# A change to a kernel

A Trainium2 kernel in Tile. Each change is traced through the code before it is run; then its result is given, and at the end why.

## The inputs

From the reference program:

~~~python
D_MODEL = 2048
BATCH = 1
SEQ = 256
DEPTH = 1
GRID_W = 64
WIN_H = 8
WIN_W = 16
Q_BLOCK = 128
HEAD_DIM = 128
NA_WIDTH = D_MODEL // 2
NA_HEADS = NA_WIDTH // HEAD_DIM
SSM_WIDTH = D_MODEL // 4
SSM_CH = 16
SSM_GROUPS = SSM_WIDTH // SSM_CH
SSM_STATE = 64
MEM_WIDTH = D_MODEL // 4
MEM_HEADS = 4
MEM_HEAD_DIM = MEM_WIDTH // MEM_HEADS
N_MEM = 256
MIX_WIDTH = NA_WIDTH + SSM_WIDTH + MEM_WIDTH
IN_WIDTH = 3 * NA_WIDTH + SSM_WIDTH + MEM_WIDTH
D_FF = 4 * D_MODEL
EPS = 1e-6
DT_MIN = 1e-3
DT_MAX = 1e-1
LAM_RE_MAX = -1e-4
kernel_name = "hybrid_natten_s5_memory_block"
_first_inputs = setup_inputs
_narrow_inputs = setup_inputs
~~~

The reference program's inputs, by name, type and shape:

~~~text
x: float32 [1, 256, 2048]
mem: float32 [1, 256, 2048]
norm_mix_pre: float32 [1, 2048]
w_in: float32 [1, 2048, 4096]
na_rpb: float32 [1, 8, 15, 31]
ssm_lam_re: float32 [1, 2, 32, 64]
ssm_lam_im: float32 [1, 2, 32, 64]
ssm_log_dt: float32 [1, 2, 32]
ssm_b_re: float32 [1, 2, 32, 64, 16]
ssm_b_im: float32 [1, 2, 32, 64, 16]
ssm_c_re: float32 [1, 2, 32, 16, 64]
ssm_c_im: float32 [1, 2, 32, 16, 64]
ssm_d: float32 [1, 32, 16]
w_glu: float32 [1, 512, 512]
b_glu: float32 [1, 512]
mem_norm: float32 [1, 2048]
w_mem_kv: float32 [1, 2048, 1024]
out_norm_na: float32 [1, 1024]
out_norm_ssm: float32 [1, 512]
out_norm_mem: float32 [1, 512]
w_out: float32 [1, 2048, 2048]
norm_mix_post: float32 [1, 2048]
norm_mlp_pre: float32 [1, 2048]
w_ff1: float32 [1, 2048, 8192]
w_ff2: float32 [1, 8192, 2048]
norm_mlp_post: float32 [1, 2048]
~~~

## The kernel

This version passes the check below. Parts that the changes do not touch are left out, as marked.

~~~python
import math
from contextlib import ExitStack
import numpy as np
import concourse.bass as bass
import concourse.tile as tile
from concourse import mybir
from concourse._compat import with_exitstack
from concourse.masks import make_identity
F32 = mybir.dt.float32
F32R = mybir.dt.float32r
I32 = mybir.dt.int32
AF = mybir.ActivationFunctionType
ALU = mybir.AluOpType
AX = mybir.AxisListType
PSUM = bass.MemoryType.PSUM
S = 256
D = 2048
KT = D // 128
DFF = 4 * D
GRID_W = 64
WIN_H = 8
WIN_W = 16
NAH = 8
MEMH = 4
EPS = 1e-6
LAM_RE_MAX = -1e-4
NB = S // 4
LEV = 6
SCALE = 128 ** -0.5
MASKED = -3.0e38
CH = 8
G1 = 6
HALF = DFF // 2 // 128
LASTK = 12
MARGIN = 200.0
MARGIN1 = 1200.0
NORM_ACT = 0
SH_V = 1e9
SH_G = 500.0
BACK_V, BACK_G, BACK_A = 2600.0, 4000.0, 2200.0
WARM0, WARM1 = 7, 10
GLU_AT = 1
V_PRE, V_MEM, V_NA, V_SSM, V_MO, V_POST, V_MLP, V_BGLU, V_D, NV = 0, 16, 32, 40, 44, 48, 64, 80, 84, 88
def plan():
    p = []
    def k_outer(m, cols, rows=KT):
        for k in range(rows):
            p.extend((m, k, c) for c in cols)
    def out_outer(m, cols, ks):
        for c in cols:
            p.extend((m, k, c) for k in ks)
    k_outer("w_in", list(range(24, 28)) + list(range(28, 32)))
    k_outer("w_mem_kv", range(8), KT - 2)
    for cols in (range(4), range(4, 8)):
        for k in range(KT - 2, KT):
            p.extend(("w_mem_kv", k, c) for c in cols)
    for g in range(2):
        k_outer("w_in", range(16 + 4 * g, 20 + 4 * g))
# ... lines 59 to 78 left out
def stream(mats):
    p = plan()
    out = np.empty((len(p) // CH, 128, CH, 128), np.float32)
    flat = {n: w.reshape(w.shape[0] // 128, 128, w.shape[1] // 128, 128) for n, w in mats.items()}
    for i, (m, k, c) in enumerate(p):
        out[i // CH, :, i % CH, :] = flat[m][k, :, c, :]
    return out.reshape(len(p) // CH, 128, CH * 128)
@with_exitstack
def hybrid_kernel(ctx: ExitStack, tc: tile.TileContext, A: dict, out: bass.AP, dbg=None):
    nc = tc.nc
    ctx.enter_context(tc.manual_schedule())
    mult, add, sub = ALU.mult, ALU.add, ALU.subtract
    clk = dict(V=0.0, G=0.0, A=0.0, E=0.0)
    chain = [None, 0.0]
    def book(e, cost):
        t = max(clk[e], clk["E"])
        if chain[0] is not None and chain[0] != e:
            t = max(t, chain[1])
        clk[e] = t + cost
        if chain[0] is not None:
            chain[:] = [e, t + cost + MARGIN]
    class Engine:
        def __init__(self, e, raw):
            self.e, self.raw = e, raw
# ... lines 103 to 129 left out
    V, G, ACT, PE = (Engine(e, r) for e, r in zip("VGAE", (nc.vector, nc.gpsimd, nc.scalar, nc.tensor)))
    const = ctx.enter_context(tc.tile_pool(name="const", bufs=1))
    wpool = ctx.enter_context(tc.tile_pool(name="wpool", bufs=3))
    small = ctx.enter_context(tc.tile_pool(name="small", bufs=4))
    ps = ctx.enter_context(tc.tile_pool(name="ps", bufs=1, space=PSUM))
    def acc():
        return ps.tile([128, 512], F32, name="acc", tag="bank", bufs=6)
    def att():
        return ps.tile([128, 512], F32, name="att", tag="bank", bufs=6)
    def big():
        return ps.tile([128, 1024], F32, name="big", tag="big", bufs=1)
    def tt(eng, o, a, b, op):
        eng.tensor_tensor(o, a, b, op=op)
    def stt(o, a, s, b, op0, op1):
        V.scalar_tensor_tensor(o, a, s, b, op0=op0, op1=op1)
    def ts(o, a, s1, op0, s2=None, op1=None, eng=None):
        if op1 is None:
            (eng or V).tensor_scalar(o, a, s1, None, op0=op0)
        else:
            (eng or V).tensor_scalar(o, a, s1, s2, op0=op0, op1=op1)
    def act(o, i, f=AF.Copy, **kw):
        ACT.activation(o, i, f, **kw)
    def split(h, l, src, g):
        act(h, src, AF.Copy, scale=g)
        stt(l, src, g, h.bitcast(F32), mult, sub)
    BD2 = const.tile([128, 2, 7, 128], F32, name="BD2")
    V.memset(BD2.rearrange("p a b c -> p (a b c)"), 0.0)
    BD = BD2[:, 0]
    vecs = const.tile([128, NV], F32, name="vecs")
    nc.scalar.dma_start(vecs, A["vecs"])
    dummy = small.tile([128, 2], F32, name="dummy", bufs=1)
    act(dummy, BD[:, 0, 0:2], AF.Exp)
    lam = const.tile([128, 3, 32], F32, name="lam")
    nc.scalar.dma_start(lam, A["lam"])
    def keep_warm(p, n):
        for _ in range(n):
            PE.matmul(p[:, 0:128], BD[:, 0, :], BD[:, 1, :], start=True, stop=True, skip_group_check=True)
    keep_warm(acc(), WARM0)
    ident = const.tile([128, 128], F32, name="ident")
    make_identity(nc, ident)
    ones = const.tile([128, 2], F32, name="ones")
    G.memset(ones, 1.0)
    mhalf = const.tile([128, 2], F32, name="mhalf")
    G.memset(mhalf, -0.5)
    pmask = const.tile([128, 2], F32, name="pmask")
    V.tensor_reduce(pmask, ident.rearrange("p (a j c) -> p j a c", a=4, j=2), axis=AX.XY, op=add)
    def col(base, i=0):
        return vecs[:, base + i:base + i + 1]
    tasks = []
    BACK = dict(V=BACK_V, G=BACK_G, A=BACK_A)
    def spawn(gen, pri=1, uses="VA", after=None):
        i = sum(1 for t in tasks if t[0] <= pri)
        tasks.insert(i, [pri, gen, clk[after] + MARGIN + MARGIN1 if after else clk["E"], uses])
        return gen
    def live(gen):
        return any(t[1] is gen for t in tasks)
    def step(t):
        chain[:] = ["", clk["E"]]
        try:
            more = next(t[1])
            t[2] = clk["E"] if more or not chain[0] else chain[1] + (MARGIN1 if t[0] <= 1 else 0.0)
        except StopIteration:
            tasks[:] = [u for u in tasks if u is not t]
            more = False
        chain[0] = None
        return more
    def tick():
        for t in list(tasks):
            more = t[2] <= clk["E"]
            while more and all(clk[e] - clk["E"] < BACK[e] for e in t[3]):
                more = step(t)
    def drain(g):
        while live(g):
            me = next(t for t in tasks if t[1] is g)
            was = dict(clk)
            clk["E"] = max(clk["E"], me[2])
            step(me)
            if clk == was:
                for t in list(tasks):
                    if t is not me:
                        step(t)
                if clk == was:
                    clk["E"] += 500.0
    def after(ns):
        t = clk["E"] + ns
        while clk["E"] < t:
            yield
    def wait_for(g):
        while live(g):
            yield
    wsrc = A["w"]
    NCHUNK = wsrc.shape[0]
    AHEAD, PREF = 2, 3
# ... lines 223 to 233 left out
    def cuts(c):
        return [0, 256, 512, CH * 128] if c == 0 else [0, CH * 128]
    def w_dma(upto):
        while W.nd <= min(upto, NCHUNK - 1):
            c = W.nd
            for f in before_dma.pop(c, ()):
                f()
            W.raw[c] = wpool.tile([128, CH * 128], F32, name="wraw", tag="wraw", bufs=3)
            for a, b in zip(cuts(c), cuts(c)[1:]):
                nc.sync.dma_start(W.raw[c][:, a:b], wsrc[c][:, a:b])
            W.nd += 1
    def conv_high(c):
        w_dma(c)
        for f in before_conv.pop(c, ()):
            f()
        keep = LASTK // 2 if c >= NCHUNK - LASTK // 2 else 0
        W.con[c] = tuple((hold[0] if keep else wpool).tile([128, CH * 128], F32R, name=n, tag=n, bufs=keep or 3)
                         for n in ("wh", "wl"))
        if c:
            act(W.con[c][0], W.raw[c])
    def conv_low(c):
        h, l = W.con[c]
        r = W.raw.pop(c)
        for a, b in zip(cuts(c), cuts(c)[1:]):
            if c == 0:
                act(h[:, a:b], r[:, a:b])
            tt(V, l[:, a:b], r[:, a:b], h[:, a:b].bitcast(F32), sub)
        W.end[c] = max(clk["A"], clk["V"])
        w_dma(c + PREF)
    def w_conv(upto):
        while W.nv <= min(upto, NCHUNK - 1):
            conv_high(W.nv)
            conv_low(W.nv)
            W.nv += 1
# ... lines 268 to 283 left out
    def mm3(o, wh, wl, xh, xl, start, stop):
        PE.matmul(o, wh, xh, start=start, stop=False, skip_group_check=True)
        PE.matmul(o, wh, xl, start=False, stop=False, skip_group_check=True)
        PE.matmul(o, wl, xh, start=False, stop=stop, skip_group_check=True)
    def mm_tok(o, fh, fl, wh, wl, start, stop):
        PE.matmul(o, fh, wh, start=start, stop=False, skip_group_check=True)
        PE.matmul(o, fh, wl, start=False, stop=False, skip_group_check=True)
        PE.matmul(o, fl, wh, start=False, stop=stop, skip_group_check=True)
    def rms(srcs, inv, name, bank=att, bcast=True, root=None, copy=True):
        v = small.tile([128, 2], F32, name="rv", tag="rv")
# ... lines 294 to 303 left out
        r = const.tile([128, 2], F32, name="rs_" + name)
# ... lines 305 to 316 left out
        b = const.tile([128, 256], F32, name="rb_" + name, tag="rb", bufs=3)
# ... lines 318 to 320 left out
    def run(g):
        while True:
            try:
                next(g)
            except StopIteration as e:
                return e.value
    def rsqrt(r, v):
        h = small.tile([128, 2], I32, name="rh", tag="rh")
        y = small.tile([128, 2], F32, name="ry", tag="ry")
        t = small.tile([128, 2], F32, name="rt", tag="rt")
        ts(h, v.bitcast(I32), 1, ALU.logical_shift_right)
        ts(y.bitcast(I32), h, -1.0, mult, 1597463007.0, add)
        ts(v, v, 0.5, mult)
        for i in range(3):
            tt(V, t, y, y, mult)
            stt(t, t, 1.0 if i < 2 else -1.0, v, mult, mult)
            stt(r if i == 2 else y, t, -1.5 if i < 2 else 1.5, y, add, mult)
    def rsqrt_pool(r, v):
        n = v.shape[1]
        y = small.tile([128, 2], F32, name="ry", tag="ry")[:, 0:n]
        t = small.tile([128, 2], F32, name="rt", tag="rt")[:, 0:n]
        tt(G, y, v, mhalf[:, 0:n], ALU.pow)
        tt(V, t, y, y, mult)
        stt(t, t, -0.5, v, mult, mult)
        stt(r, t, 1.5, y, add, mult)
    A1 = ExitStack()
    A2 = ExitStack()
    a1 = A1.enter_context(tc.tile_pool(name="a1", bufs=1, side="left"))
    a2 = A2.enter_context(tc.tile_pool(name="a2", bufs=1, side="right"))
    xH = a1.tile([128, KT, 256], F32R, name="xH", tag="x16", bufs=2)
    xL = a1.tile([128, KT, 256], F32R, name="xL", tag="x16", bufs=2)
    xst, mst = {}, {}
    sums = {}
    def x_in(k0, k1):
        q = k0 // 8
        if q not in xst:
            xst[q] = a2.tile([128, 8, 256], F32, name="xst", tag="AB", bufs=2)
        nc.sync.dma_start(xst[q][:, k0 - 8 * q:k1 - 8 * q, :], A["xT"][:, k0:k1, :])
    def m_in(q):
        mst[q] = a1.tile([128, 4, 256], F32, name="mst", tag="xst", bufs=2)
        nc.sync.dma_start(mst[q], A["memT"][:, 4 * q:4 * q + 4, :])
    def sumsq(name, src, eng=None, **kw):
        if name not in sums:
            sums[name] = a1.tile([128, 256], F32, name="sum_" + name, tag="sums", bufs=2)
            act(sums[name], src, AF.Square, **kw)
            return
        q = a1.tile([128, 256], F32, name="sq", tag="sq", bufs=2)
        act(q, src, AF.Square, **kw)
        tt(G, sums[name], sums[name], q, add)
    def x_prep(k):
        src = xst[k // 8][:, k % 8, :]
        split(xH[:, k, :], xL[:, k, :], src, col(V_PRE, k))
    tokst, part = {}, {}
    TOK = D // 2
    def tok_in(name, i):
        tokst[name, i] = a1.tile([128, TOK], F32, name="tokst", tag="v", bufs=2)
        t, h = i // 2, i % 2
        nc.sync.dma_start(tokst[name, i], A[name][:, t, h * TOK:(h + 1) * TOK])
    def tok_sum(name, i):
        if name not in part:
            part[name] = small.tile([128, 2, 2], F32, name="part_" + name, bufs=1)
        t, h = i // 2, i % 2
        q = tokst.pop((name, i))
        act(q, q, AF.Square, accum_out=part[name][:, t, h:h + 1])
    memS = {}
    def m_prep(k):
        src = mst[k // 4][:, k % 4, :]
        m = a1.tile([128, 2, 256], F32R, name="memS", tag="asb", bufs=4)
        memS[k] = m
        split(m[:, 0, :], m[:, 1, :], src, col(V_MEM, k))
    def at(table, c, f, *a):
        table.setdefault(c, []).append(lambda: f(*a))
# ... lines 393 to 407 left out
    def t32(name):
        return const.tile([128, 32], F32, name=name)
    lr, th, lbr, lbi, cfr, cfi = (t32(n) for n in ("lr", "th", "lbr", "lbi", "cfr", "cfi"))
    pw = a2.tile([128, LEV, 3, 32], F32, name="pw")
    def s32(name):
        return small.tile([128, 32], F32, name=name, tag=name, bufs=1)
    def gs(o, a, s1, op0, s2, op1):
        lam_ops.append(lambda: ts(o, a, s1, op0, s2, op1, eng=G))
    def gt(o, a, b, op):
        lam_ops.append(lambda: tt(G, o, a, b, op))
    def horner(p, x, cs):
        gs(p, x, cs[0], mult, cs[1], add)
        for c in cs[2:]:
            gt(p, p, x, mult)
            gs(p, p, c, add, 1.0, mult)
    def nearest(k, x, f):
        gs(k, x, f, mult, 12582912.0, add)
        gs(k, k, -12582912.0, add, 1.0, mult)
    def minus(r, x, k, parts, t):
        for i, c in enumerate(parts):
            gs(t, k, -c, mult, 0.0, add)
            gt(r, x if i == 0 else r, t, add)
    def exp32(o, x):
        t, n, r = s32("t"), s32("k"), s32("r")
        ni = small.tile([128, 32], I32, name="eni", tag="eni", bufs=1)
        gs(o, x, 88.0, ALU.min, -87.0, ALU.max)
        nearest(n, o, 1.4426950408889634)
        minus(r, o, n, (0.693359375, -2.12194440054690583e-4), t)
        gs(ni, n, 127.0, add, 8388608.0, mult)
        horner(t, r, [1.0 / math.factorial(i) for i in range(7, 0, -1)] + [1.0])
        gt(o, t, ni.bitcast(F32), mult)
    lam_ops = []
    def lam_list():
        LR, LI, LD = lam[:, 0, :], lam[:, 1, :], lam[:, 2, :]
# ... lines 442 to 467 left out
        gt(t, sn, k, mult)
        gt(c, c, t, sub)
        gt(s, sn, y, mult)
        gt(t, cs, k, mult)
        gt(s, s, t, add)
        gt(lbr, mag, c, mult)
        gt(lbi, mag, s, mult)
        den, a, b = k, q, sn
        gt(den, lr, lr, mult)
        gt(t, LI, LI, mult)
        gt(den, den, t, add)
        lam_ops.append(lambda: V.reciprocal(den, den))
        gs(r, lbr, -1.0, add, 1.0, mult)
        gt(a, r, lr, mult)
        gt(b, lbi, LI, mult)
        gt(a, a, b, add)
        gt(cfr, a, den, mult)
        gt(a, lbi, lr, mult)
        gt(b, r, LI, mult)
        gt(a, a, b, sub)
        gt(cfi, a, den, mult)
        lam_ops.append(lambda: lam_done.append(1))
        pc, psn = lbr, lbi
        for l in range(-1, LEV):
            a, b = (cs, sn) if l < 0 else (pw[:, l, 2, :], pw[:, l, 1, :])
            gt(t, psn, psn, mult)
            gt(a, pc, pc, mult)
            gt(a, a, t, sub)
            gt(b, pc, psn, mult)
            gt(b, b, b, add)
            if l >= 0:
                gs(pw[:, l, 0, :], b, -1.0, mult, 0.0, add)
            pc, psn = a, b
        lam_ops.append(lambda: pw_done.append(1))
    def lam_task():
        lam_list()
        for f in lam_ops:
            f()
            if clk["G"] > clk["E"] + 1600.0:
                yield
    W0, CC, XS = {}, {}, {}
    def bcd(x, u0, n, k):
        return x[:, 8 * u0:8 * (u0 + n)][:, None, :, None].to_broadcast([128, 2, 8 * n, k])
    uT = a2.tile([128, 4, 256], F32, name="uT")
    U4 = a2.tile([128, 16, NB], F32, name="U4")
    wx = a2.tile([128, 8, 4, 2, 16], F32, name="wx")
    V.memset(wx.rearrange("p n l j b -> p (n l j b)"), 0.0)
    def prep_b(ut):
        W0[ut] = a2.tile([128, 2, 2, 4, 2, 16], F32, name="W0", tag="W0", bufs=2)
        raw = W0[ut].rearrange("p d c q j b -> p (d c q j b)")[:, 0:256]
        nc.sync.dma_start(raw, A["b"][:, ut])
        w = a2.tile([128, 2, 2, 4, 4, 16], F32, name="W", tag="W", bufs=1)
        yield from after(6000.0)
        par = a2.tile([128, 4, 2, 2, 4], F32, name="par", tag="par", bufs=1)
        for i, x in enumerate((cfr, cfi, lbr, lbi)):
            act(par[:, i], x[:, 8 * ut:8 * ut + 8].rearrange("p (d q) -> p d q", d=2)[:, :, None, :]
                .to_broadcast([128, 2, 2, 4]))
        for l in range(4):
            o = w[:, :, :, :, l, :]
            src = (w[:, :, :, :, l - 1, :].rearrange("p d c q b -> p (d c q) b") if l
                   else raw.rearrange("p (n b) -> p n b", b=16))
            r_, i_ = (par[:, 2 * min(l, 1) + i].rearrange("p d c q -> p (d c q)")[:, :, None].to_broadcast([128, 16, 16])
                      for i in range(2))
            t = a2.tile([128, 2, 2, 4, 16], F32, name="pt", tag="pt", bufs=1)
            tt(V, t.rearrange("p d c q b -> p (d c q) b"), src, i_, mult)
            tt(V, o.rearrange("p d c q b -> p (d c q) b"), src, r_, mult)
            tt(V, o[:, :, 0], o[:, :, 0], t[:, :, 1], sub)
            tt(V, o[:, :, 1], o[:, :, 1], t[:, :, 0], add)
            yield True
        yield
        act(W0[ut].rearrange("p d c q j b -> p (d c q) j b"),
            w[:, :, :, :, 0, :].rearrange("p d c q b -> p (d c q) b")[:, :, None, :].to_broadcast([128, 16, 2, 16]))
        w0_done.add(ut)
        wt = a2.tile([128, 2, 2, 4, 128], F32, name="W1T", tag="W1T", bufs=1)
        for d in range(2):
            for j in range(2):
                h = slice(64 * j, 64 * j + 64)
                act(wx[h, :, ::-1 if d == 0 else 1, j, :], w[h, d].rearrange("p c q l b -> p (c q) l b"))
            yield
            for c in range(2):
                p = att()
                for q in range(4):
                    PE.transpose(p[:, q * 128:(q + 1) * 128], wx[:, 4 * c + q].rearrange("p l j b -> p (l j b)"), ident)
                act(wt[:, d, c].rearrange("p q m -> p (q m)"), p)
            yield
        yield from until(lambda: ssm_done)
        if ut % 2 == 0:
            XS[ut // 2] = a2.tile([128, 2, 16, NB], F32, name="XS", tag="AB", bufs=2)
        for d in range(2):
            p = att()
            X = p.rearrange("p (c q m) -> p c q m", c=2, q=4)
            for c in range(2):
                for q in range(4):
                    PE.matmul(X[:, c, q, :], wt[:, d, c, q, :], U4[:, 4 * ut + q, :], start=True, stop=True,
                              skip_group_check=True)
            c0 = 8 * (ut % 2) + 4 * d
            o = XS[ut // 2][:, :, c0:c0 + 4, :]
            act(o[:, :, :, ::-1] if d else o, X)
            yield
        xs_done.add(ut)
    def prep_c(ut):
        cc = CC[ut] = a2.tile([128, 4, 2, 8, 32], F32, name="CC", tag="CC", bufs=2)
        nc.sync.dma_start(cc[:, 0], A["c"][:, ut])
        yield from after(6000.0)
        act(cc[:, 0, 1], cc[:, 0, 1], AF.Copy, scale=-1.0)
        for l in range(1, 4):
            C, L = cc[:, l - 1], cc[:, l]
            t = a2.tile([128, 2, 8, 32], F32, name="ps", tag="ps", bufs=1)
            tt(G, t, C, bcd(lbi, ut, 1, 32), mult)
            tt(G, L, C, bcd(lbr, ut, 1, 32), mult)
            tt(G, L[:, 0], L[:, 0], t[:, 1], add)
            tt(G, L[:, 1], L[:, 1], t[:, 0], sub)
            yield True
        yield
    def k0(ut):
        p = att()
        cc = CC[ut]
        for d in range(2):
            for q in range(4):
                for c in range(2):
                    PE.matmul(p[32 * q:32 * q + 32, 96 * d:96 * d + 96],
                              W0[ut][:, d, c, q].rearrange("p j b -> p (j b)"),
                              cc[:, 0:3, c, 4 * d + q, :], start=(c == 0), stop=(c == 1), skip_group_check=True,
                              tile_position=(0, 32 * q))
        BD = BD2[:, ut % 2]
        for q in range(4):
            r = slice(32 * q, 32 * q + 32)
            for j in range(2):
                act(BD[r, 0:6, 32 * q + 16 * j:32 * q + 16 * j + 16],
                    p[r, 0:192].rearrange("p (a b) -> p a b", a=6)[:, :, 16 * j:16 * j + 16], AF.Copy,
                    scale=pmask[r, j:j + 1])
        yield
        tt(V, BD[:, 6, :], BD[:, 0, :], BD[:, 3, :], add)
        stt(BD[:, 0:7:3, :], ident[:, None, :].to_broadcast([128, 3, 128]), col(V_D, ut), BD[:, 0:7:3, :], mult, add)
    def tree(g):
        X = XS[g]
        cols = slice(16 * g, 16 * g + 16)
        for up, l in [(1, l) for l in range(LEV)] + [(0, l) for l in range(LEV - 2, -1, -1)]:
            h = 1 << l
            d0 = 2 * h - 1 if up else 3 * h - 1
            n = len(range(d0, NB, 2 * h))
            dst, src = X[:, :, :, d0::2 * h], X[:, :, :, d0 - h:NB - h:2 * h]
            t = a2.tile([128, 2, 16, NB // 2], F32, name="ps", tag="ps", bufs=1)[:, :, :, 0:n]
            tt(G, t, src[:, ::-1], pw[:, l, 0:2, cols][:, :, :, None].to_broadcast([128, 2, 16, n]), mult)
            tt(G, dst, dst, t, add)
            tt(G, t, src, pw[:, l, 2, cols][:, None, :, None].to_broadcast([128, 2, 16, n]), mult)
            tt(G, dst, dst, t, add)
            yield True
        yield
    yg = uT
    yHL = {}
    def ssm_out(ut):
        p = att()
        BD = BD2[:, ut % 2]
        for n, (m, i, k, o) in enumerate(((6, 1, 2, 1), (0, 0, 1, 0), (3, 3, 1, 3), (1, 0, 2, 1), (4, 2, 2, 1),
                                          (2, 0, 1, 2), (5, 3, 1, 1))):
            PE.matmul(p[:, o * NB:(o + k) * NB], BD[:, m, :], uT[:, ut, i * NB:(i + k) * NB], start=(n == 0),
                      stop=False, skip_group_check=True)
        H = XS[ut // 2]
        for i in range(4):
            for d in range(2):
                l = (i + 1) % 4 if d == 0 else (4 - i) % 4
                for c in range(2):
                    for q in range(4):
                        h = H[:, c, 8 * (ut % 2) + 4 * d + q, :]
                        if d == 0:
                            o0, h = (1, h[:, 0:NB - 1]) if l else (0, h)
                        else:
                            o0, h = (0, h[:, NB - 2::-1]) if l else (0, h[:, ::-1])
                        n = NB - 1 if l else NB
                        PE.matmul(p[32 * q:32 * q + 32, i * NB + o0:i * NB + o0 + n], CC[ut][:, l, c, 4 * d + q, :],
                                  h, start=False, stop=(i == 3 and d == 1 and c == 1), skip_group_check=True,
                                  tile_position=(0, 32 * q))
        y = yg[:, ut, :]
        t = a2.tile([128, 256], F32, name="gt", tag="gt", bufs=1)
        act(y, p[:, 0:256])
        act(t, p[:, 0:256], AF.Square)
        out_done.add(ut)
        yield
        ts(t, t, 0.044715, mult, 1.0, add, eng=G)
        tt(G, t, t, y, mult)
        act(t, t, AF.Tanh, scale=math.sqrt(2.0 / math.pi))
        yield
        stt(yg[:, ut, :], t, 1.0, y, add, mult)
        if dbg:
            dbg(f"y{ut}", y)
        yield
    ssm_done = []
    prepc, k0s, trees, out_done, w0_done, xs_done = (set() for _ in range(6))
    lam_done, pw_done = [], []
    def until(f):
        while not f():
            yield
    def prep_task():
        yield from until(lambda: lam_done)
        for ut in range(4):
            yield from until(lambda: ut < 2 or ut - 2 in k0s)
            yield from prep_b(ut)
    def pool_task():
        for g in range(2):
            for ut in (2 * g, 2 * g + 1):
                yield from until(lambda: ut < 2 or ut - 2 in out_done)
                yield from prep_c(ut)
                prepc.add(ut)
            yield from until(lambda: pw_done and 2 * g in xs_done and 2 * g + 1 in xs_done)
            yield from tree(g)
            trees.add(g)
    def k0_task():
        for ut in range(4):
            yield from until(lambda: ut in prepc and ut in w0_done and (ut < 2 or ut - 2 in out_done))
            yield from k0(ut)
            k0s.add(ut)
            yield
    def ssm_task():
        for ut in range(4):
            yield from until(lambda: ut // 2 in trees and ut in k0s)
            yield from ssm_out(ut)
        yield from ssm_fin()
    def ssm_fin():
        yHL["H"] = a2.tile([128, 4, 256], F32R, name="yH", tag="AB", bufs=2)
        yHL["L"] = a2.tile([128, 4, 256], F32R, name="yL", tag="AB", bufs=2)
        half = const.tile([128, 1], F32, name="half")
        V.memset(half, 0.5)
        for ut in range(4):
            split(yHL["H"][:, ut, :], yHL["L"][:, ut, :], yg[:, ut, :], half)
            yield True
    def att_task(qk, vt, bias, hl, name, gcol):
# ... lines 695 to 699 left out
        P = a1.tile([128, 2, 256], F32, name="P", tag="asb", bufs=4)
        Pf = P.rearrange("p a b -> p (a b)")
        if bias is None:
            ts(Pf, p, -SCALE, mult)
        else:
            stt(Pf, p, -SCALE, bias.rearrange("p a b -> p (a b)"), mult, sub)
        mn = small.tile([128, 2], F32, name="mn", tag="mn")
        sm = small.tile([128, 2], F32, name="sm", tag="sm")
        V.tensor_reduce(mn, P, axis=AX.X, op=ALU.min)
        for t in range(2):
            act(P[:, t, :], P[:, t, :], AF.Exp, bias=mn[:, t:t + 1], scale=-1.0, accum_out=sm[:, t:t + 1])
        yield
        V.reciprocal(sm, sm)
        for t in range(2):
            if NORM_ACT:
                act(P[:, t, :], P[:, t, :], AF.Copy, scale=sm[:, t:t + 1])
            else:
                ts(P[:, t, :], P[:, t, :], sm[:, t:t + 1], mult)
        yield
        p = att()
        for kt in range(2):
            for t in range(2):
                PE.transpose(p[:, kt * 256 + t * 128:kt * 256 + (t + 1) * 128], P[:, t, kt * 128:(kt + 1) * 128],
                             ident)
        PT = a1.tile([128, 2, 256], F32, name="PT", tag="asb", bufs=4)
        act(PT.rearrange("p a b -> p (a b)"), p)
        yield
        p = att()
        for kt in range(2):
            PE.matmul(p[:, 0:256], vt[:, kt, :], PT[:, kt, :], start=(kt == 0), stop=(kt == 1),
                      skip_group_check=True)
        if gcol is None:
            act(hl, p[:, 0:256])
        else:
            split(hl[0], hl[1], p[:, 0:256], gcol)
        sumsq(name, p[:, 0:256])
        yield
    def first():
        yield from lam_task()
        spawn(pool_task(), 4, "G")
    spawn(first(), 2, "G")
    spawn(prep_task(), 3, "VA")
    spawn(k0_task(), 3, "VA")
    st = spawn(ssm_task(), 5, "GA")
    st_rx = {}
    def rx_task():
        st_rx["t"], st_rx["b"] = yield from rms(part["xt"], 1.0 / D, "x")
    pu = big()
    pq = [att(), att()]
    def g0out(o):
        return pu[:, o * 256:(o + 1) * 256] if o < 4 else pq[(o - 4) // 2][:, (o % 2) * 256:(o % 2) * 256 + 256]
    for k in range(KT):
        if k == 13:
            rx = spawn(rx_task(), pri=1)
        for o in range(8):
            wh, wl = take(1)
            mm3(g0out(o), wh, wl, xH[:, k, :], xL[:, k, :], start=(k == 0 and o % 2 == 0), stop=(k == KT - 1))
    qkm = a1.tile([128, MEMH, 2, 256], F32, name="qkm")
    drain(rx)
    def g0_evac():
        b = st_rx["b"]
        tt(V, uT, pu.rearrange("p (a b) -> p a b", a=4), b[:, None, :].to_broadcast([128, 4, 256]), mult)
        for j in range(2):
            tt(V, qkm[:, 2 * j:2 * j + 2, 0, :], pq[j].rearrange("p (a b) -> p a b", a=2),
               b[:, None, :].to_broadcast([128, 2, 256]), mult)
        yield
        for q in range(4):
            for i in range(4):
                o = U4[32 * i:32 * i + 32, q:16:4, :]
                s = uT[32 * q:32 * q + 32, :, i * NB:(i + 1) * NB]
                if i % 2:
                    act(o, s)
                else:
                    V.tensor_copy(o, s)
            if q == 1:
                yield
        ssm_done.append(1)
        if dbg:
            dbg("uT", uT.rearrange("p a b -> p (a b)"))
        yield
    ge = spawn(g0_evac(), pri=1)
    def rm_task():
        st_rx["mt"], st_rx["mb"] = yield from rms(part["mt"], 1.0 / D, "m")
    pk = [acc(), acc()]
    pv = [acc(), acc()]
    def mem_k(k):
        for o in range(4):
            wh, wl = take(1)
            m = memS[k]
            mm3(pk[o // 2][:, (o % 2) * 256:(o % 2) * 256 + 256], wh, wl, m[:, 0, :], m[:, 1, :],
                start=(k == 0 and o % 2 == 0), stop=(k == KT - 1))
    def mem_v(k):
        wh, wl = take(4)
        m = memS[k]
        for t in range(2):
            s = slice(t * 128, (t + 1) * 128)
            mm_tok(pv[t], m[:, 0, s], m[:, 1, s], wh, wl, start=(k == 0), stop=(k == KT - 1))
    for k in range(KT):
        if k == 12:
            rm = spawn(rm_task(), pri=1)
        if k < KT - 2:
            mem_k(k)
# ... lines 802 to 808 left out
    mixm = a1.tile([128, 2, MEMH, 256], F32R, name="mixm", tag="mix")
    yna = a1.tile([128, NAH, 256], F32, name="yna")
    rsX, rbX = st_rx["t"], st_rx["b"]
    memt = []
    vm = a1.tile([128, 2, 512], F32, name="v", tag="v", bufs=2)
    for j in range(2):
        tt(V, qkm[:, 2 * j:2 * j + 2, 1, :], pk[j].rearrange("p (a b) -> p a b", a=2),
           st_rx["mb"][:, None, :].to_broadcast([128, 2, 256]), mult)
    for t in range(2):
        act(vm[:, t, :], pv[t], AF.Copy, scale=st_rx["mt"][:, t:t + 1])
    def mem_task():
        for h in range(MEMH):
            yield from att_task(qkm[:, h], vm[:, :, h * 128:(h + 1) * 128], None, (mixm[:, 0, h, :], mixm[:, 1, h, :]),
                                "mo", col(V_MO, h))
        st_rx["mo"], _ = yield from rms([sums["mo"]], 1.0 / 512, "mo", bcast=False)
    mt = spawn(mem_task(), pri=1, after="V")
    naT = []
    biasT = {}
    def load_bias(h):
        biasT[h] = a1.tile([128, 2, 256], F32, name="bias", tag="xst", bufs=2)
        nc.sync.dma_start(biasT[h], A["bias"][h])
    for g in range(2):
        pv2 = [acc(), acc()]
        for k in range(KT):
            wh, wl = take(4)
            for t in range(2):
                s = slice(t * 128, (t + 1) * 128)
                mm_tok(pv2[t], xH[:, k, s], xL[:, k, s], wh, wl, start=(k == 0), stop=(k == KT - 1))
        vt = a1.tile([128, 2, 512], F32, name="v", tag="v", bufs=2)
        for t in range(2):
            act(vt[:, t, :], pv2[t], AF.Copy, scale=rsX[:, t:t + 1])
        for h in range(4 * g, 4 * g + 4):
            load_bias(h)
# ... lines 842 to 847 left out
            qk = a1.tile([128, 2, 256], F32, name="qk", tag="qk", bufs=2)
            tt(V, qk, pp.rearrange("p (a b) -> p a b", a=2), rbX[:, None, :].to_broadcast([128, 2, 256]), mult)
            hh = h % 4
            naT.append(spawn(att_task(qk, vt[:, :, hh * 128:(hh + 1) * 128], biasT[h], yna[:, h, :], "na", None),
                             pri=1, after="V"))
    drain(mt)
    acc1 = a1.tile([128, 2, D], F32, name="acc1", tag="x16", bufs=2)
    mixn = a1.tile([128, 2, NAH, 256], F32R, name="mixn", tag="x16", bufs=2)
    def na_fin():
        for h in range(NAH):
            yield from wait_for(naT[h])
            split(mixn[:, 0, h, :], mixn[:, 1, h, :], yna[:, h, :], col(V_NA, h))
            yield
    def na_rms():
        yield from wait_for(nf)
        st_rx["na"], _ = yield from rms([sums["na"]], 1.0 / 1024, "na", bcast=False)
    nf = spawn(na_fin(), pri=1)
    nr = spawn(na_rms(), pri=1)
    def out_group(mh, ml, n):
        po = [acc(), acc()]
        for k in range(n):
            wh, wl = take(4)
            for t in range(2):
                s = slice(t * 128, (t + 1) * 128)
                mm_tok(po[t], mh[:, k, s], ml[:, k, s], wh, wl, start=(k == 0), stop=(k == n - 1))
        return po
    def quarter(o):
        return slice(o * 512, (o + 1) * 512)
# ... lines 876 to 881 left out
    def glu():
# ... lines 883 to 889 left out
        def fin():
            hb = const.tile([128, 4], F32, name="hb")
            ts(hb, vecs[:, V_BGLU:V_BGLU + 4], 0.5, mult)
            g4 = const.tile([128, 4], F32, name="g4")
            ts(g4, vecs[:, V_SSM:V_SSM + 4], 0.25, mult)
            m = a1.tile([128, 2, 4, 256], F32R, name="mixs", tag="mix")
            mixs["H"], mixs["L"] = m[:, 0], m[:, 1]
            for o in range(4):
                t = a2.tile([128, 256], F32, name="gt", tag="gt", bufs=1)
# ... lines 899 to 907 left out
        return spawn(fin(), pri=0)
    def post1(o, po):
        yield from wait_for(nr)
        for t in range(2):
            a = acc1[:, t, quarter(o)]
            stt(a, po[t], st_rx["na"][:, t:t + 1], a, mult, add)
        yield
# ... lines 915 to 926 left out
    x1 = X1.enter_context(tc.tile_pool(name="xp", bufs=1, side="right")).tile([128, 2, D], F32, name="x1")
    def load_x1(o, t):
        nc.sync.dma_start(x1[:, t, quarter(o)], A["xt"][:, t, quarter(o)])
# ... lines 930 to 935 left out
    s1 = small.tile([128, 2, 4], F32, name="s1", bufs=1)
    gpost = {}
    def load_post(o):
        gpost[o] = a1.tile([128, 512], F32, name="gpost", tag="xst", bufs=2)
        nc.sync.dma_start(gpost[o], A["post"][:, quarter(o)].to_broadcast([128, 512]))
    for o in range(2):
        load_post(o)
    r1, v1 = (small.tile([128, 2], F32, name=n, bufs=1) for n in ("r1", "v1"))
    def evac2(t, c, p):
        a = acc1[:, t, c]
        stt(a, p, st_rx["s"][:, t:t + 1], a, mult, add)
    def square2(t, c, total):
        a = acc1[:, t, c]
        q = a1.tile([128, 512], F32, name="sq2", tag="asb", bufs=4)[:, c.start % 512:(c.stop - 1) % 512 + 1]
        act(q, a, AF.Square, accum_out=total)
    def post2(o, po):
        for t in range(2):
            evac2(t, quarter(o), po[t])
        yield
        for t in range(2):
            square2(t, quarter(o), s1[:, t, o:o + 1])
            a = acc1[:, t, quarter(o)]
            tt(G, a, a, gpost[o], mult)
        if o < 2:
            load_post(o + 2)
        yield
    pt = []
# ... lines 963 to 965 left out
    W.cap = W.cur + 2
    ws = [take(4) for _ in range(4)]
    sx = small.tile([128, 1], F32, name="sx", bufs=1)
    parts = ((0, slice(1536, 2048), s1[:, 0, 3:4]), (1, slice(1536, 1792), s1[:, 1, 3:4]), (1, slice(1792, 2048), sx))
    pl = []
    for t, c, _ in parts:
# ... lines 972 to 983 left out
    first = W.nv
    conv_high(first)
    V.tensor_reduce(v1, s1, axis=AX.X, op=add)
# ... lines 987 to 992 left out
    B = ExitStack()
    bp = B.enter_context(tc.tile_pool(name="bp", bufs=1, side="right"))
    hs = bp.tile([128, KT, 2, 256], F32R, name="hs")
    hT = {}
    def x1_part(c):
        for t in range(2):
            if c.stop <= 256:
                stt(x1[:, t, c], acc1[:, t, c], r1[:, t:t + 1], x1[:, t, c], mult, add)
            else:
                act(acc1[:, t, c], acc1[:, t, c], AF.Copy, scale=r1[:, t:t + 1])
                tt(G, x1[:, t, c], x1[:, t, c], acc1[:, t, c], add)
    def h_turn(k):
        p = att()
        for t in range(2):
            PE.transpose(p[:, t * 128:(t + 1) * 128], x1[:, t, k * 128:(k + 1) * 128], ident)
        hT[k] = p
    def h_high(k):
        act(hs[:, k, 0, :], hT[k][:, 0:256], AF.Copy, scale=col(V_MLP, k))
    def h_low(k):
        stt(hs[:, k, 1, :], hT[k][:, 0:256], col(V_MLP, k), hs[:, k, 0, :].bitcast(F32), mult, sub)
    def h_prep(k):
        h_turn(k)
        h_high(k)
        h_low(k)
    def ff1(p, wh, wl, k, start, stop):
        PE.matmul(p[:, 0:512], wh, hs[:, k].rearrange("p a b -> p (a b)"), start=start, stop=False,
                  skip_group_check=True)
        PE.matmul(p[:, 256:512], wl, hs[:, k, 0, :], start=False, stop=stop, skip_group_check=True)
# ... lines 1021 to 1031 left out
    W.cap = NCHUNK
# ... lines 1033 to 1056 left out
    C = ExitStack()
    cp = C.enter_context(tc.tile_pool(name="cp", bufs=1, side="left"))
    fH = cp.tile([128, HALF, 256], F32R, name="fH", tag="fH")
    fL = cp.tile([128, HALF, 256], F32R, name="fL", tag="fL")
    facc = cp.tile([128, 2, D], F32, name="facc")
    g3t = {}
    def load_g3(o):
        g3t[o] = cp.tile([128, 512], F32, name="g3", tag="g3", bufs=2)
        nc.sync.dma_start(g3t[o], A["g3"][:, o * 512:(o + 1) * 512].to_broadcast([128, 512]))
    fs = small.tile([128, 2, 4], F32, name="fs", bufs=1)
    def f_evac(p, o):
        r, f = (cp.tile([128, 512], F32, name=n, tag=n, bufs=2)[:, 0:256] for n in ("fr", "ff"))
        act(r, p[:, 0:256])
        tt(V, r, r, p[:, 256:512], add)
        stt(f, r, 0.0, r, ALU.max, mult)
        yield
        act(fH[:, o, :], f)
        tt(V, fL[:, o, :], f, fH[:, o, :].bitcast(F32), sub)
    def g1_evac():
        for o in range(G1):
            yield from f_evac(pg[o], o)
            yield
    s3 = small.tile([128, 2, 4], F32, name="s3", bufs=1)
    def x1_task():
        for o in range(4):
            for t in range(2):
                q = cp.tile([128, 512], F32, name="ff", tag="ff", bufs=2)
                act(q, x1[:, t, quarter(o)], AF.Square, accum_out=s3[:, t, o:o + 1])
            yield
        V.tensor_reduce(vb, s3, axis=AX.X, op=add)
        ts(vb, vb, 1.0 / D, mult, EPS, add)
        rsqrt_pool(rt, vb)
    rt, r22, r24, vb, v, y, tn, r = (small.tile([128, 2], F32, name=n, bufs=1)
                                 for n in ("rt2", "r22", "r24", "vb", "fv", "fy", "ft", "fr2"))
    def fin_pre():
        load_g3(3)
        tt(V, r22, rt, rt, mult)
        stt(r24, r22, 1.0 / D, r22, mult, mult)
        V.tensor_reduce(vb, fs[:, :, 0:3], axis=AX.X, op=add)
        tt(V, vb, vb, r24, mult)
        ts(vb, vb, EPS, add)
    def fin(t, p):
        s = slice(t, t + 1)
        f, q = (cp.tile([128, 512], F32, name=n, tag=n, bufs=2) for n in ("fr", "ff"))
        act(q, p, AF.Square, accum_out=fs[:, t, 3:4])
# ... lines 1102 to 1108 left out
        c = slice(512, 1024)
        act(facc[:, t, c], facc[:, t, c], AF.Copy, scale=r[:, s])
        tt(G, facc[:, t, c], facc[:, t, c], x1[:, t, c], add)
        for o in (0, 2, 3, 1):
            c = slice(o * 512, (o + 1) * 512)
            if o != 1:
                stt(facc[:, t, c], facc[:, t, c] if o < 3 else f, r[:, s], x1[:, t, c], mult, add)
            nc.sync.dma_start(out[t, :, c], facc[:, t, c])
    fe = []
    ge = spawn(g1_evac(), 2)
    for half in range(2):
        o0 = G1 if half == 0 else 0
        for o in range(o0, HALF):
# ... lines 1122 to 1126 left out
            for k in range(KT):
                wh, wl = take(1)
                ff1(pp, wh, wl, k, k == 0, k == KT - 1)
            fe.append(spawn(f_evac(pp, o), 1))
        drain(fe[-1])
        if half == 0:
            xt = spawn(x1_task(), 3, "VA")
        else:
            drain(xt)
            B.close()
            E = ExitStack()
            hold.append(E.enter_context(tc.tile_pool(name="hp", bufs=1, side="right")))
        for o in range(4):
# ... lines 1140 to 1147 left out
            held = {}
            s0, s1 = o < 3 or half == 0, o < 3 or half == 1
            for k in range(HALF):
                wh, wl = take(4)
                for t in range(2):
                    if t == 1 and half == 1 and o == 3 and k >= HALF - LASTK:
                        held[k] = wh, wl
                        continue
                    s = slice(t * 128, (t + 1) * 128)
                    mm_tok(po[t], fH[:, k, s], fL[:, k, s], wh, wl, start=(s0 and k == 0), stop=(s1 and k == HALF - 1))
            c = slice(o * 512, (o + 1) * 512)
            if half == 1 and o < 3:
                load_g3(o)
# ... lines 1161 to 1165 left out
            if o < 3:
                for t in range(2):
                    if half == 0:
                        act(facc[:, t, c], po[t])
                    else:
                        tt(V, facc[:, t, c], po[t], facc[:, t, c], add)
                        q = cp.tile([128, 512], F32, name="ff", tag="ff", bufs=2)
                        act(q, facc[:, t, c], AF.Square, accum_out=fs[:, t, o:o + 1])
                        tt(G, facc[:, t, c], facc[:, t, c], g3t[o][:, :], mult)
        if half == 0:
            fH = cp.tile([128, HALF, 256], F32R, name="fH", tag="fH")
            fL = cp.tile([128, HALF, 256], F32R, name="fL", tag="fL")
# ... lines 1178 to 1180 left out
PERM = np.concatenate([np.arange(i, S, 4) for i in range(4)])
def arrange(inputs):
    I = {k: np.asarray(v) for k, v in inputs.items()}
    f = lambda n: I[n][0]
    def fmajor(a):
        return np.ascontiguousarray(a.T.reshape(KT, 128, a.shape[0]).transpose(1, 0, 2))
    def cols(v):
        return v.reshape(-1, 128).T
    A = {}
    A["w"] = stream({n: f(n) for n in ("w_in", "w_mem_kv", "w_glu", "w_out", "w_ff1", "w_ff2")})
    A["xT"] = fmajor(I["x"][0][PERM])
    A["memT"] = fmajor(I["mem"][0])
    A["vecs"] = np.ascontiguousarray(np.concatenate(
        [cols(f(n)) for n in ("norm_mix_pre", "mem_norm", "out_norm_na", "out_norm_ssm", "out_norm_mem",
                              "norm_mix_post", "norm_mlp_pre", "b_glu")] + [cols(f("ssm_d").reshape(-1))], axis=1))
    A["xt"] = np.ascontiguousarray(I["x"][0][PERM].reshape(2, 128, D).transpose(1, 0, 2))
    A["mt"] = np.ascontiguousarray(I["mem"][0].reshape(2, 128, D).transpose(1, 0, 2))
    A["post"] = np.ascontiguousarray(f("norm_mix_post").reshape(1, D))
    A["g3"] = np.ascontiguousarray(f("norm_mlp_post").reshape(1, D))
    def per_state(v):
        return v.reshape(2, 4, 4, 2, 64).transpose(3, 4, 1, 0, 2).reshape(128, 32)
    ldt = np.broadcast_to(f("ssm_log_dt")[:, :, None], (2, 32, 64))
    A["lam"] = np.ascontiguousarray(np.stack([per_state(f("ssm_lam_re")), per_state(f("ssm_lam_im")), per_state(ldt)],
                                             axis=1))
    def blocks(re, im, axis):
        return np.stack([a.reshape(2, 4, 4, 2, 64, 16).transpose(3, 4, 1, 0, 2, 5).reshape(128, 4, 2, 4, 16)
                         for a in (re, im)], axis=axis)
    A["b"] = np.ascontiguousarray(blocks(f("ssm_b_re"), f("ssm_b_im"), 3).reshape(128, 4, 256))
    c = blocks(f("ssm_c_re").transpose(0, 1, 3, 2), f("ssm_c_im").transpose(0, 1, 3, 2), 2).reshape(128, 4, 2, 8, 16)
    A["c"] = np.zeros((128, 4, 2, 8, 32), np.float32)
    for j in range(2):
        A["c"][64 * j:64 * j + 64, ..., 16 * j:16 * j + 16] = c[64 * j:64 * j + 64]
    rows = S // GRID_W
    kh, kw = min(WIN_H, rows), WIN_W
    t = np.arange(S)
    r, c = t // GRID_W, t % GRID_W
    r0, c0 = np.clip(r - kh // 2, 0, rows - kh), np.clip(c - kw // 2, 0, GRID_W - kw)
    inside = ((r[None] >= r0[:, None]) & (r[None] < r0[:, None] + kh)
              & (c[None] >= c0[:, None]) & (c[None] < c0[:, None] + kw))
    dr = np.clip(r[None] - r[:, None] + WIN_H - 1, 0, 2 * WIN_H - 2)
    dc = np.clip(c[None] - c[:, None] + WIN_W - 1, 0, 2 * WIN_W - 2)
    b = np.where(inside[None], f("na_rpb")[:, dr, dc], np.float32(MASKED))
    b = b[:, PERM][:, :, PERM].reshape(NAH, 2, 128, S).transpose(0, 2, 1, 3)
    A["bias"] = np.ascontiguousarray(b.astype(np.float32, copy=False))
    return A
def kernel(**inputs):
# ... lines 1227 to 1230 left out
    A = {k[3:-5]: nc.dram_tensor(k, v.shape, mybir.dt.from_np(v.dtype), kind="ExternalInput").ap()
         for k, v in arrays.items()}
    out = nc.dram_tensor("out_0_dram", (2, 128, D), F32, kind="ExternalOutput").ap()
    with tile.TileContext(nc) as tc:
        hybrid_kernel(tc, A, out)
    r = run_bass_kernel_spmd(nc, [arrays], core_ids=[0])
    y = np.asarray(r.results[0]["out_0_dram"])
    return np.ascontiguousarray(y.reshape(4, NB, D).transpose(1, 0, 2)).reshape(1, S, D)
~~~

## The check

Each version is built for the chip and then run in the instruction-level simulator with its race detector on. The run must end, and the outputs must be finite and agree with the reference within bounds. A version can fail by a data race, a semaphore race, a deadlock, NaN or inf, wrong values, a read of memory that it has not written, or a refusal by the build. The simulator fills memory that was never written with NaN and refuses most reads of bytes that still belong to an earlier tile. Tile gives a tile its slot at its first write; tiles of one tag take their slots in the order in which the code first writes them, while other ready work may be reordered; a deadlock over slots is found when the kernel is built.

## Change 1, to the kernel above

~~~diff
--- before.py
+++ after.py
@@ -34,7 +34,6 @@
 LASTK = 12
 MARGIN = 200.0
 MARGIN1 = 1200.0
-NORM_ACT = 0
 SH_V = 1e9
 SH_G = 500.0
 BACK_V, BACK_G, BACK_A = 2600.0, 4000.0, 2200.0
@@ -152,7 +151,7 @@
     def split(h, l, src, g):
         act(h, src, AF.Copy, scale=g)
         stt(l, src, g, h.bitcast(F32), mult, sub)
-    BD2 = const.tile([128, 2, 7, 128], F32, name="BD2")
+    BD2 = const.tile([128, 2, 6, 128], F32, name="BD2")
     V.memset(BD2.rearrange("p a b c -> p (a b c)"), 0.0)
     BD = BD2[:, 0]
     vecs = const.tile([128, NV], F32, name="vecs")
@@ -565,19 +564,27 @@
             act(o[:, :, :, ::-1] if d else o, X)
             yield
         xs_done.add(ut)
+    CCs = [a2.tile([128, 64, 32], F32, name="CC") for _ in range(2)]
+    for t in CCs:
+        G.memset(t.rearrange("p n b -> p (n b)"), 0.0)
     def prep_c(ut):
-        cc = CC[ut] = a2.tile([128, 4, 2, 8, 32], F32, name="CC", tag="CC", bufs=2)
-        nc.sync.dma_start(cc[:, 0], A["c"][:, ut])
+        cw = a2.tile([128, 4, 2, 8, 16], F32, name="Cw", tag="W", bufs=1)
+        nc.sync.dma_start(cw[:, 0], A["c"][:, ut])
         yield from after(6000.0)
-        act(cc[:, 0, 1], cc[:, 0, 1], AF.Copy, scale=-1.0)
+        act(cw[:, 0, 1], cw[:, 0, 1], AF.Copy, scale=-1.0)
         for l in range(1, 4):
-            C, L = cc[:, l - 1], cc[:, l]
-            t = a2.tile([128, 2, 8, 32], F32, name="ps", tag="ps", bufs=1)
-            tt(G, t, C, bcd(lbi, ut, 1, 32), mult)
-            tt(G, L, C, bcd(lbr, ut, 1, 32), mult)
-            tt(G, L[:, 0], L[:, 0], t[:, 1], add)
-            tt(G, L[:, 1], L[:, 1], t[:, 0], sub)
+            C, L = cw[:, l - 1], cw[:, l]
+            t = a2.tile([128, 2, 8, 16], F32, name="pt", tag="pt", bufs=1)
+            tt(V, t, C, bcd(lbi, ut, 1, 16), mult)
+            tt(V, L, C, bcd(lbr, ut, 1, 16), mult)
+            tt(V, L[:, 0], L[:, 0], t[:, 1], add)
+            tt(V, L[:, 1], L[:, 1], t[:, 0], sub)
             yield True
+        yield
+        for j in range(2):
+            h = slice(64 * j, 64 * j + 64)
+            act(CCs[ut % 2][h, :, 16 * j:16 * j + 16], cw[h].rearrange("p l c q b -> p (l c q) b"))
+        CC[ut] = CCs[ut % 2].rearrange("p (l c q) b -> p l c q b", l=4, c=2)
         yield
     def k0(ut):
         p = att()
@@ -597,8 +604,6 @@
                     p[r, 0:192].rearrange("p (a b) -> p a b", a=6)[:, :, 16 * j:16 * j + 16], AF.Copy,
                     scale=pmask[r, j:j + 1])
         yield
-        tt(V, BD[:, 6, :], BD[:, 0, :], BD[:, 3, :], add)
-        stt(BD[:, 0:7:3, :], ident[:, None, :].to_broadcast([128, 3, 128]), col(V_D, ut), BD[:, 0:7:3, :], mult, add)
     def tree(g):
         X = XS[g]
         cols = slice(16 * g, 16 * g + 16)
@@ -608,10 +613,10 @@
             n = len(range(d0, NB, 2 * h))
             dst, src = X[:, :, :, d0::2 * h], X[:, :, :, d0 - h:NB - h:2 * h]
             t = a2.tile([128, 2, 16, NB // 2], F32, name="ps", tag="ps", bufs=1)[:, :, :, 0:n]
-            tt(G, t, src[:, ::-1], pw[:, l, 0:2, cols][:, :, :, None].to_broadcast([128, 2, 16, n]), mult)
-            tt(G, dst, dst, t, add)
-            tt(G, t, src, pw[:, l, 2, cols][:, None, :, None].to_broadcast([128, 2, 16, n]), mult)
-            tt(G, dst, dst, t, add)
+            tt(V, t, src[:, ::-1], pw[:, l, 0:2, cols][:, :, :, None].to_broadcast([128, 2, 16, n]), mult)
+            tt(V, dst, dst, t, add)
+            tt(V, t, src, pw[:, l, 2, cols][:, None, :, None].to_broadcast([128, 2, 16, n]), mult)
+            tt(V, dst, dst, t, add)
             yield True
         yield
     yg = uT
@@ -619,8 +624,8 @@
     def ssm_out(ut):
         p = att()
         BD = BD2[:, ut % 2]
-        for n, (m, i, k, o) in enumerate(((6, 1, 2, 1), (0, 0, 1, 0), (3, 3, 1, 3), (1, 0, 2, 1), (4, 2, 2, 1),
-                                          (2, 0, 1, 2), (5, 3, 1, 1))):
+        for n, (m, i, k, o) in enumerate(((0, 0, 3, 0), (3, 1, 3, 1), (1, 0, 2, 1), (4, 2, 2, 1), (2, 0, 1, 2),
+                                          (5, 3, 1, 1))):
             PE.matmul(p[:, o * NB:(o + k) * NB], BD[:, m, :], uT[:, ut, i * NB:(i + k) * NB], start=(n == 0),
                       stop=False, skip_group_check=True)
         H = XS[ut // 2]
@@ -640,8 +645,8 @@
                                   tile_position=(0, 32 * q))
         y = yg[:, ut, :]
         t = a2.tile([128, 256], F32, name="gt", tag="gt", bufs=1)
-        act(y, p[:, 0:256])
-        act(t, p[:, 0:256], AF.Square)
+        stt(y, y, col(V_D, ut), p[:, 0:256], mult, add)
+        act(t, y, AF.Square)
         out_done.add(ut)
         yield
         ts(t, t, 0.044715, mult, 1.0, add, eng=G)
@@ -660,15 +665,14 @@
             yield
     def prep_task():
         yield from until(lambda: lam_done)
-        for ut in range(4):
-            yield from until(lambda: ut < 2 or ut - 2 in k0s)
-            yield from prep_b(ut)
-    def pool_task():
+        for f, ut in ((prep_b, 0), (prep_c, 0), (prep_b, 1), (prep_c, 1), (prep_b, 2), (prep_b, 3), (prep_c, 2),
+                      (prep_c, 3)):
+            yield from until(lambda: ut < 2 or ut - 2 in (k0s if f is prep_b else out_done))
+            yield from f(ut)
+            if f is prep_c:
+                prepc.add(ut)
+    def tree_task():
         for g in range(2):
-            for ut in (2 * g, 2 * g + 1):
-                yield from until(lambda: ut < 2 or ut - 2 in out_done)
-                yield from prep_c(ut)
-                prepc.add(ut)
             yield from until(lambda: pw_done and 2 * g in xs_done and 2 * g + 1 in xs_done)
             yield from tree(g)
             trees.add(g)
@@ -677,7 +681,6 @@
             yield from until(lambda: ut in prepc and ut in w0_done and (ut < 2 or ut - 2 in out_done))
             yield from k0(ut)
             k0s.add(ut)
-            yield
     def ssm_task():
         for ut in range(4):
             yield from until(lambda: ut // 2 in trees and ut in k0s)
@@ -711,10 +714,7 @@
         yield
         V.reciprocal(sm, sm)
         for t in range(2):
-            if NORM_ACT:
-                act(P[:, t, :], P[:, t, :], AF.Copy, scale=sm[:, t:t + 1])
-            else:
-                ts(P[:, t, :], P[:, t, :], sm[:, t:t + 1], mult)
+            act(P[:, t, :], P[:, t, :], AF.Copy, scale=sm[:, t:t + 1])
         yield
         p = att()
         for kt in range(2):
@@ -734,12 +734,10 @@
             split(hl[0], hl[1], p[:, 0:256], gcol)
         sumsq(name, p[:, 0:256])
         yield
-    def first():
-        yield from lam_task()
-        spawn(pool_task(), 4, "G")
-    spawn(first(), 2, "G")
+    spawn(lam_task(), 2, "G")
     spawn(prep_task(), 3, "VA")
     spawn(k0_task(), 3, "VA")
+    spawn(tree_task(), 4, "V")
     st = spawn(ssm_task(), 5, "GA")
     st_rx = {}
     def rx_task():
@@ -767,10 +765,7 @@
             for i in range(4):
                 o = U4[32 * i:32 * i + 32, q:16:4, :]
                 s = uT[32 * q:32 * q + 32, :, i * NB:(i + 1) * NB]
-                if i % 2:
-                    act(o, s)
-                else:
-                    V.tensor_copy(o, s)
+                act(o, s)
             if q == 1:
                 yield
         ssm_done.append(1)
@@ -1207,9 +1202,7 @@
                          for a in (re, im)], axis=axis)
     A["b"] = np.ascontiguousarray(blocks(f("ssm_b_re"), f("ssm_b_im"), 3).reshape(128, 4, 256))
     c = blocks(f("ssm_c_re").transpose(0, 1, 3, 2), f("ssm_c_im").transpose(0, 1, 3, 2), 2).reshape(128, 4, 2, 8, 16)
-    A["c"] = np.zeros((128, 4, 2, 8, 32), np.float32)
-    for j in range(2):
-        A["c"][64 * j:64 * j + 64, ..., 16 * j:16 * j + 16] = c[64 * j:64 * j + 64]
+    A["c"] = np.ascontiguousarray(c)
     rows = S // GRID_W
     kh, kw = min(WIN_H, rows), WIN_W
     t = np.arange(S)
~~~

### Trace

**1. The hunks in order.**
- `NORM_ACT` is removed, and the softmax normalisation becomes an `act` Copy with `scale=sm[:, t:t+1]`.
- `BD2` shrinks from 7 to 6 blocks.
- `CCs` adds two persistent [128, 64, 32] tiles in `a2`, zeroed by `G.memset`.
- `prep_c` works in `cw` [128, 4, 2, 8, 16] (tag "W", bufs=1) with scratch tag "pt" on V, then copies into `CCs[ut % 2]`.
- `k0` loses `BD[:, 6]` and the D term on the diagonal.
- `tree` moves from G to V.
- `ssm_out` has a new list of six matmuls, and the D term is added by `stt` from PSUM.
- `prep_task` interleaves `prep_b` and `prep_c`. `tree_task` replaces `pool_task`, and one `yield` goes from `k0_task`.
- The `U4` copies all run on ScalarE.
- The host passes `A["c"]` unpadded as (128, 4, 2, 8, 16).

**2. What did the old matmul list compute?** A tuple (m, i, k, o) adds `BD[m]` applied to `uT` phases i..i+k-1 into output phases o..o+k-1, each phase being NB = 64 columns.
- (6,1,2,1): phases 1 and 2 get (BD0 + BD3 + D)u.
- (0,0,1,0): phase 0 gets (BD0 + D)u0.
- (3,3,1,3): phase 3 gets (BD3 + D)u3.
- `BD[:, 0:7:3, :]` is blocks 0, 3 and 6. Block 6 was summed before D was added, so D enters once per phase.

The totals are BD0 on phases 0..2, BD3 on phases 1..3, and D on all four.

**3. What does the new list compute?**
- (0,0,3,0) puts BD0 on phases 0..2, columns 0:192.
- (3,1,3,1) puts BD3 on phases 1..3, columns 64:256.
- The last four tuples are unchanged.
- `stt(y, y, col(V_D, ut), p[:, 0:256], mult, add)`, with `yg = uT`, gives y = u·D + p over all 256 columns. The old `ident * col(V_D, ut)` was a diagonal scale per partition, which is the same term.

The highest block index in use is 5, and `k0` writes `BD[r, 0:6, ...]`, so six blocks suffice.

**4. Do columns 192:256 accumulate onto stale PSUM data?** The first matmul has `start=True`, 128 output partitions and columns 0:192. The Trainium skill, "PSUM — Partial Sum Buffer", states that the first-matmul flag clears the written-bits of the whole bank on the quadrants written, and that a later matmul without the flag overwrites where the bit is clear. The second matmul therefore adds on 64:192 and overwrites 192:256. The remaining four land on 64:192, 64:192, 128:192 and 64:128, where the bits are set. All 256 columns are written before the state matmuls.

**5. Is the new `stt` legal and ordered?** It has one SBUF tensor, an SBUF pointer scalar starting at partition 0, and one PSUM tensor, which is within the limit of one PSUM tensor input. It overwrites `uT[:, ut, :]`, which the six matmuls and the `U4` copies read. All of those are traced earlier, because `ssm_out` follows `trees`, which follows `xs_done`, which follows `ssm_done`. The write is thus a tracked write-after-read. `act(t, y, AF.Square)` squares the complete y, as the old square of `p` did when D was already inside.

**6. Does `CCs` hold the same layout as the old `CC`?** The host formerly placed partitions 64j..64j+63 in columns 16j..16j+15 with zeros elsewhere, and the recurrence kept the zeros. Now `act(CCs[ut % 2][h, :, 16*j:16*j+16], cw[h].rearrange(...))` copies a [64, 64, 16] block, with (l c q) = 4·2·8 = 64.
- For j = 0 it writes partitions 0:64, columns 0:16.
- For j = 1 it writes partitions 64:128, columns 16:32.
- The other blocks keep the memset's zeros on every trip.

The view `l=4, c=2` gives q = 8, so `cc[:, 0:3, c, 4*d+q, :]` has the same strides as before. All of `cw` is written before the copy: l = 0 by the DMA and l = 1..3 by the loop. The four `tt` lines match the old ones with width 16.

**7. Is a `CCs` buffer overwritten while still needed?** `prep_c(2)` writes `CCs[0]` after `until(... 0 in out_done)`. `out_done.add(ut)` follows every matmul of `ssm_out(0)`, and `k0(0)` precedes it through `ut in k0s`. The same holds for `prep_c(3)` and `CCs[1]`. `CC[ut]` is set before `prepc.add(ut)`, which gates `k0`. The memsets are traced at definition, ahead of every spawn. Both tiles carry `name="CC"` and no tag, and the old code gave `tag="CC", bufs=2` explicitly.

**8. How many slots do the two `CCs` tiles get?** The pool is `a2 = ... tc.tile_pool(name="a2", bufs=1, side="right")`. The call `a2.tile([128, 64, 32], F32, name="CC")` passes no `tag` and no `bufs`. A tile given neither `tag=` nor `offset=` takes its name as tag. The passing code's separate untagged tiles use distinct names, for example `t32(n)` for each name and `"rs_" + name`. Both tiles therefore fall under one tag with the pool's bufs = 1, a single slot of 64·32·4 = 8192 bytes.

**9. Following that single slot.**
- `G.memset` on `CCs[0]` is its first write and takes the slot.
- `G.memset` on `CCs[1]` needs the slot, so it waits for the release of `CCs[0]`, which depends on all its accessors.
- The accessors include the copy in `prep_c(2)`, `k0(2)` and the matmuls of `ssm_out(2)`.
- `k0(0)` reads `CCs[0]` only after `prep_c(0)`, which reads `lbi` and `lbr`. Those are written by the G instructions of `lam_task`, traced after both memsets.

If G holds trace order under `manual_schedule`, the cycle closes there: memset 1 waits on `prep_c(0)`, which waits on `lbr`, which sits behind memset 1.

If other ready work may pass the blocked memset, a cycle remains through the slots.
- `cw` of `prep_c(1)` holds the one "W" slot until its copy into `CCs[1]` has run.
- That copy needs `CCs[1]`'s slot.
- `CCs[0]` is released only after the copy of `prep_c(2)`, whose `cw` needs the "W" slot. Tiles of one tag are first written in code order, so it comes after `prep_c(1)`'s `cw`.

The cycle holds on every schedule.

**10. The remaining places.**
- The sharing of "W" and "pt" is sequential inside `prep_task`, and both shapes keep their sizes of 4096 and 1024 bytes.
- Without the slot fault the trace-time gates progress: `k0(0)` and `k0(1)` free `prep_b(2)` and `prep_b(3)`, and `tree(0)` frees `ssm_out(0)`.
- `tree`'s two SBUF inputs both start at partition 0.
- `lbr` and `lbi` are traced before `prep_c` through `lam_done`.
- SBUF use does not grow.
- The bodies of `__getattr__`, `call` and `take` are left out and are not used here.

**11. Weighing.** The arithmetic, the PSUM flags and the layouts close. The open fault is two simultaneously live tiles named "CC" in a bufs=1 pool with no tag or bufs of their own. It is met at build time, before any value is computed, and it does not depend on timing. The forecast is a deadlock over slots found when the kernel is built.

Verdict before the run: it deadlocks (chance of passing: 7 in 100).

### Result

The version deadlocked.

~~~text
DeadlockException: Deadlock detected!
Tile CC_116 (needed by I-118, InstMemset from kernel.py::127) is waiting for a slot of tag 'CC' (without tag= or offset=, a tile's tag is its name) of pool 'a2' (bufs=1); all of that tag's slots are held by CC_115.
Tile wraw_691 (needed by I-692, InstDMACopy from kernel.py::242) is waiting for a slot of tag 'wraw' (without tag= or offset=, a tile's tag is its name) of pool 'wpool' (bufs=3); all of that tag's slots are held by wraw_572, wraw_612, wraw_652.
If the tiles on a line above must be live at the same time, raise bufs= for their tag or give some of them another tag.
  line 1227, in kernel: with tile.TileContext(nc) as tc:
~~~

## Trying a fix

Steps 8 and 9 found this fault: CC_115 is `CCs[0]`, holding the only slot of tag 'CC' in 'a2', and CC_116 is `CCs[1]`, whose `G.memset` is I-118. The wraw_691 line shows the weight stream stalled too. The `CCs` line must supply two slots.

~~~diff
--- before.py
+++ after.py
@@ -565,5 +565,5 @@
             yield
         xs_done.add(ut)
-    CCs = [a2.tile([128, 64, 32], F32, name="CC") for _ in range(2)]
+    CCs = [a2.tile([128, 64, 32], F32, name="CC", tag="CC", bufs=2) for _ in range(2)]
     for t in CCs:
         G.memset(t.rearrange("p n b -> p (n b)"), 0.0)
~~~

With two slots both `CCs` tiles are live together, so neither memset waits for the other tile's release. The pair takes 2·8192 = 16384 bytes per partition, exactly what the old `CC` tag took, so space should not run out. The `prep_task` gates and the sequential "W" and "pt" slots still progress. The remaining risk is a fault that the build error hid, in the rearranged tasks or in left-out lines; it seems small. Chance of passing: 88 in 100.

The patched version passed the check.

The run confirms that two slots for tag "CC" let the build finish and the outputs agree with the reference; the patched version was not run on a chip. The patch cures the fault: both buffers are live together, as the change intended. It adds no order and gives up no overlap and no part of the change. The other hunks were tested only together with it, so none is proven alone. The printed lines show no other place to mend.

## Why change 1 failed

The deciding rule comes from the message and from how Tile places tiles: a tile given neither `tag=` nor `offset=` takes its name as its tag, and tiles of one tag share that tag's slots. Before the change the call carried `tag="CC", bufs=2` and made one tile per `ut`, with `ut - 2 in out_done` gating the reuse.

On a chip. The build stops while the instructions are being ordered, so no program exists and nothing reaches a chip.

The trace in hindsight. Steps 8 and 9 decided it and hold: step 8 counted the slots, and step 9 followed the wait through the code.

Step 8 inferred the name-as-tag rule from the passing code's naming, and the message confirms it. Step 9 left open whether G keeps trace order, which rests on `tc.manual_schedule()` and the left-out body of `Engine`. The message does not say which cycle closes, and the "W" cycle does not depend on that order. The trace named no second fault, and the run showed none. The patched version keeps the matmul list, the `stt` and the "W"/"pt" sharing of steps 3 to 7 and 10, and it passes in the simulator.

To carry over. When a change replaces a rotating `tag=..., bufs=2` tile with persistent tiles that are live together and made in a loop or comprehension, check that each has its own name or tag, or that `bufs` covers them all. Tiles of one pool and one name, given neither `tag=` nor `offset=`, share one tag's slots, as many as the pool's `bufs` where the call gives none.
